# A change to a kernel

A Trainium2 kernel in raw Bass. Each change is traced through the code before it is run; then its result is given, and at the end why.

## The inputs

From the reference program:

~~~python
D_MODEL = 1024
BATCH = 1
SEQ = 256
DEPTH = 1
RET_HEADS = 4
RET_QK_DIM = 64
RET_V_DIM = 128
RET_CHUNK = 128
RET_WIDTH = RET_HEADS * RET_V_DIM
MOBA_HEADS = 8
MOBA_HEAD_DIM = 64
MOBA_WIDTH = MOBA_HEADS * MOBA_HEAD_DIM
MOBA_BLOCK = 256
MOBA_TOPK = 3
MOBA_QBLOCK = 64
REL_BUCKETS = 32
REL_MAX_DIST = 128
D_FF = -(-8 * D_MODEL // (3 * 256)) * 256
MIX_WIDTH = RET_WIDTH + MOBA_WIDTH
IN_COLS = 2 * RET_HEADS * RET_QK_DIM + 2 * RET_WIDTH + 3 * MOBA_WIDTH
EPS = 1e-6
ROPE_BASE = 10000.0
kernel_name = "hybrid_retention_moba_sandwich_block"
_drawn_inputs = setup_inputs
def setup_inputs(seed: int = 0) -> dict:
    key = jax.random.key(seed)
    ks = jax.random.split(key, 12)
    f32 = jnp.float32
    def w(k, shape, fan_in):
        return jax.random.normal(k, shape, f32) * fan_in ** -0.5
    def gain(k):
        return 1.0 + 0.02 * jax.random.normal(k, (DEPTH, D_MODEL), f32)
    return {
        "x": jax.random.normal(ks[0], (BATCH, SEQ, D_MODEL), f32),
        "w_in": w(ks[1], (DEPTH, D_MODEL, IN_COLS), D_MODEL),
        "w_out": w(ks[2], (DEPTH, MIX_WIDTH, D_MODEL), MIX_WIDTH),
        "pre_mix_norm": gain(ks[3]),
        "post_mix_norm": gain(ks[4]),
        "pre_ffn_norm": gain(ks[5]),
        "post_ffn_norm": gain(ks[6]),
        "rel_bias": 0.5 * jax.random.normal(ks[7], (REL_BUCKETS, MOBA_HEADS), f32),
        "w_gate": w(ks[8], (DEPTH, D_MODEL, D_FF), D_MODEL),
        "w_up": w(ks[9], (DEPTH, D_MODEL, D_FF), D_MODEL),
        "w_down": w(ks[10], (DEPTH, D_FF, D_MODEL), D_FF),
    }
def setup_inputs(seed=0):
    import zlib
    import numpy as np
    out = dict(_drawn_inputs(seed))
    spreads = {}
    factors = {'post_mix_norm': 3.484, 'pre_ffn_norm': 3.235, 'post_ffn_norm': 4.753}
    for name, (base, spread) in spreads.items():
        noise = np.random.default_rng([zlib.crc32(name.encode()), seed]).standard_normal(out[name].shape)
        drawn = base * np.exp(spread * noise) if base else spread * noise
        out[name] = __import__('jax').numpy.asarray(drawn.astype(out[name].dtype))
    for name, factor in factors.items():
        out[name] = (out[name] * factor).astype(out[name].dtype)
    return out
~~~

## The kernel

This version passes the check below. Parts that the changes do not touch are left out, as marked.

~~~python
import math
from contextlib import ExitStack
import numpy as np
import concourse.bass as bass
from concourse import mybir
F32 = mybir.dt.float32
F32R = mybir.dt.float32r
BF16 = mybir.dt.bfloat16
ALU = mybir.AluOpType
ACT = mybir.ActivationFunctionType
AX_X = mybir.AxisListType.X
P = 128
D = 1024
S = 256
NT = S // P
NK = D // P
RH, RD, RV = 4, 64, 128
MH, MD = 8, 64
MB = MH * MD // P
IN_COLS = 2 * RH * RD + 2 * RH * RV + 3 * MH * MD
DFF = -(-8 * D // (3 * 256)) * 256
EPS = 1e-6
BUCKETS, MAX_DIST = 32, 128
CW = 512
UNIT = 1024
RQK_COL, RV_COL, RG_COL, MQ_COL, MK_COL, MV_COL = range(6)
ORDER = [MQ_COL, MK_COL, MV_COL, RQK_COL, RV_COL, RG_COL]
NG = IN_COLS // CW
UPG = NK * CW // UNIT
KPU = UNIT // CW
N_IN = NG * UPG
WOUT_K = [4, 5, 6, 7, 0, 1, 2, 3]
N_OUT = len(WOUT_K)
FG = 256
NF = DFF // FG
GU = NK * 2 * FG // UNIT
DN = FG * D // (P * UNIT)
PER = GU + DN
RAW = 6
RING = 8
DRING = 4
HALVED = 4
WARM = 10
LEAD = 4
LO_UNITS = {16: [], 17: [20], 18: [21], 19: [22, 23]}
MASKED = 1e30
REV = 2 * P + S // 2
Q_T, K_T, S0, RQK_T = 6, 9, 10, 18
PT_LAG, PV_LAG = 2, 3
RS_SLOT = {19: [0], 20: [1, 2], 21: [3]}
RS_BANK = [0, 0, 1, 0]
RPV_SLOT = {21: [0, 1], 22: [2, 3]}
EVAC = [17, 21]
XG_U = 22
def backwards(ap):
    *outer, (step, n) = [list(d) for d in ap.ap]
    return bass.AP(ap.tensor, ap.offset + (n - 1) * step, [*outer, [-step, n]])
def hybrid_layer(nc, xt, x, g_post_mix, g_pre_ffn, g_post_ffn, rel_bias,
                 w_in, w_out, w_gu, w_dn, ident_c, rope_c, decay_c, bucket_c, bias_row, out):
    with ExitStack() as ctx:
        def sb(name, shape, dt=F32, scope=ctx):
            return scope.enter_context(nc.sbuf_tensor(name, shape, dt))
        def sem(name):
            return ctx.enter_context(nc.semaphore(name))
# ... lines 65 to 86 left out
        RET_ = 4
        FACTORS = [(what, t) for what in (X_, RET_, MIX_, X1_, F_) for t in range(NT)]
        with ExitStack() as attn:
# ... lines 90 to 94 left out
            erec = sb("erec", [P, NT, MH], scope=attn)
            rms4 = sb("rms4", [P, NT, RH], scope=attn)
            rs4 = sb("rs4", [P, NT, RH], scope=attn)
            with ExitStack() as early:
                qn = sb("qn", [P, NT, CW], scope=early)
                kn = sb("kn", [P, NT, CW], scope=early)
                xT = sb("xT", [P, NK + NK * S], scope=early)
                rel = sb("rel", [BUCKETS + 1, MH], scope=early)
                bucket = sb("bucket", [BUCKETS + 1, REV], scope=early)
                brow = sb("brow", [MH, REV], scope=early)
            with ExitStack() as late:
                rot = sb("rot", [P, NT, CW], scope=late)
                rk = sb("rk", [P, RH // 2, S], scope=late)
                rqz = sb("rqz", [P, RH, S], scope=late)
                rs = sb("rs", [P, RH, 3 * P], scope=late)
                with ExitStack() as mid:
                    bias = sb("bias", [P, MH, S], scope=mid)
                    qT = sb("qT", [P, MB, S], scope=mid)
                    kz = sb("kz", [P, MH, S], scope=mid)
                    pr = sb("pr", [P, 3, 3 * P], scope=mid)
                    pT = sb("pT", [P, 2, 3 * P], scope=mid)
                with ExitStack() as tail:
                    ret = sb("ret", [P, NT, CW], scope=tail)
                    gate = sb("gate", [P, NT, CW], scope=tail)
                    mix = sb("mix", [P, NT, D], scope=tail)
        with ExitStack() as ffn:
            d_hi = sb("d_hi", [P, DRING, UNIT], F32R, scope=ffn)
            d_lo = sb("d_lo", [P, DRING, UNIT], F32R, scope=ffn)
            h_hi = sb("h_hi", [P, NT, DN, P], F32R, scope=ffn)
# ... lines 124 to 128 left out
        bank01 = ctx.enter_context(nc.psum_tensor("bank01", [P, 2, CW], F32))
        bank23 = ctx.enter_context(nc.psum_tensor("bank23", [P, 2, CW], F32))
        bank45 = ctx.enter_context(nc.psum_tensor("bank45", [P, 2, CW], F32))
        bank67 = ctx.enter_context(nc.psum_tensor("bank67", [P, 2, CW], F32))
        pj = [bank01, bank23]
        wk = bank45
        po = bank67
# ... lines 136 to 138 left out
        def pg(g):
            return bank45 if isinstance(g, int) and g == 1 else bank01
        def pt(g):
            return bank01 if isinstance(g, int) and g == 0 else bank45
# ... lines 143 to 159 left out
        rope_loaded = sem("rope_loaded")
# ... lines 161 to 179 left out
        vz_zeroed = sem("vz_zeroed")
        pn_ready = sem("pn_ready")
        ahead_hi = sem("ahead_hi")
        ahead_lo = sem("ahead_lo")
        rv_nat = sem("rv_nat")
        rot_ready = sem("rot_ready")
        gate_ready = sem("gate_ready")
        q_turned = sem("q_turned")
        k_turned = sem("k_turned")
        r_turned = sem("r_turned")
        qT_ready = sem("qT_ready")
        kT_ready = sem("kT_ready")
        kT_odd = sem("kT_odd")
        kz_zeroed = sem("kz_zeroed")
        rqz_zeroed = sem("rqz_zeroed")
        rT_ready = sem("rT_ready")
        s_done = sem("s_done")
        l_ready = sem("l_ready")
        p_ready = sem("p_ready")
        pt_done = sem("pt_done")
        pT_ready = sem("pT_ready")
        pv_done = sem("pv_done")
        rs_done = sem("rs_done")
        rs_ready = sem("rs_ready")
        ro_done = sem("ro_done")
        sq4_done = sem("sq4_done")
# ... lines 206 to 229 left out
        out_stored = sem("out_stored")
        def gu_n(g, s):
            return N_IN + N_OUT + GU + PER * (g - 1) + s
        def dn_n(g, j):
            if isinstance(g, int) and g == NF - 1:
                return N_IN + N_OUT + GU + PER * g + j
            return N_IN + N_OUT + GU + PER * g + GU + j
        assert PER == RAW
        def po_heads(j):
            return po[:, j, :].rearrange("p (n i) -> p n i", i=P)
        def turned_heads(m, j):
            return m[:, 4 + 2 * j:6 + 2 * j, :].rearrange("p b (t i) -> p (b t) i", i=P)
        def gain(k):
            return xT[:, k:k + 1]
        def x_block(k):
            return xT[:, NK + k * S:NK + (k + 1) * S]
        def wait_x_block(eng, k):
            if k == 0:
                eng.wait_ge(xt_first, 16)
            elif k == 1 or k % KPU == 0:
                eng.wait_ge(xt_loaded[k // KPU], 16)
        def wait_raw(eng, n, rounds=0):
            eng.wait_ge(raw_loaded[n % RAW], 16 * rounds + 16 * (n // RAW + 1))
        def wait_factor(eng, what, t):
            eng.wait_ge(rstd_ready, FACTORS.index((what, t)) + 1)
        def wait_projection(eng, group, t):
            if t == 0:
                eng.wait_ge(proj_done, group + 1)
            else:
                eng.wait_ge(w_used, UPG * (group + 1))
        def wait_mixer(eng, t, c):
            if (t, c) == (1, 1):
                eng.wait_ge(w_used, N_IN + N_OUT)
            else:
                eng.wait_ge(wm_done, 2 * t + c + 1)
        def wait_gate_up(eng, g, t):
            if t == 0:
                eng.wait_ge(gu_done, g + 1)
            else:
                eng.wait_ge(w_used, GU * g + (N_IN + N_OUT + GU))
        def wait_down(eng, g, t):
            if t == 0:
                eng.wait_ge(dn_done, g + 1)
            else:
                eng.wait_ge(d_used, DN * g + DN)
        block = ctx.enter_context(nc.Block())
        @block.sync
        def _(sp):
            def load(n, slot, src):
                if not (isinstance(n, int) and n < RAW):
                    sp.wait_ge(lo_ready, n - RAW + 1)
                sp.dma_start(raw[:, slot, :], src).then_inc(raw_loaded[slot], 16)
            def load_x(k0, k1, done):
                a, b = (NK + k0 * S if k0 else 0), NK + k1 * S
                sp.dma_start(xT[:, a:b], xt[:, a:b]).then_inc(done, 16)
            for n in range(N_IN):
# ... lines 286 to 289 left out
                if n < HALVED:
                    for i in range(KPU):
                        sp.dma_start(raw[:, n, i * CW:(i + 1) * CW], w_in[n][:, i * CW:(i + 1) * CW]
                                     ).then_inc(raw_half[n] if i == 0 else raw_loaded[n], 16)
                        if n == 0:
                            load_x(i, i + 1, xt_first if i == 0 else xt_loaded[0])
# ... lines 296 to 302 left out
                if n == 12:
                    sp.dma_start(rope[:, :, :, :], rope_c).then_inc(rope_loaded, 16)
                if n == 15:
                    sp.dma_start(decay[:, :, :], decay_c).then_inc(decay_loaded, 16)
# ... lines 307 to 315 left out
            def group(g, n0):
                for s in range(GU):
                    load(gu_n(g, s), (n0 + s) % RAW, w_gu[GU * g + s])
                for j in range(DN):
                    load(dn_n(g - 1, j), (n0 + GU + j) % RAW, w_dn[DN * (g - 1) + j])
# ... lines 321 to 336 left out
        def _(pool):
            def factor(i):
                what, t = FACTORS[i]
                src = rms4[:, t, :] if what == RET_ else va[:, what, t:t + 1]
                dst = rs4[:, t, :] if what == RET_ else rstd[:, what, t:t + 1]
                pool.wait_ge(var_ready, i + 1)
                pool.tensor_tensor(dst, src, half[:, 0:src.shape[1]], ALU.pow).then_inc(rstd_ready, 1)
            pool.memset(rel[BUCKETS:BUCKETS + 1, :], 1.0).then_inc(rel_one, 1)
            pool.wait_ge(rel_one, 1)
            pool.memset(half[:, :], -0.5).then_inc(half_ready, 1)
            pool.wait_ge(half_ready, 1)
            for odd in range(2):
                rows = slice(64 - 64 * odd, 128 - 64 * odd)
                pool.memset(kz[rows, odd:MH:2, :], 0.0).then_inc(kz_zeroed, 1)
                pool.wait_ge(kz_zeroed, odd + 1)
            for odd in range(2):
                pool.memset(vz[:, :, :, odd, 1 - odd, :], 0.0).then_inc(vz_zeroed, 1)
                pool.wait_ge(vz_zeroed, odd + 1)
            pool.wait_ge(brow_ready, 1)
            pool.dma_start(bias_row, brow[:, :]).then_inc(brow_stored, 16)
            for i in range(NT):
                factor(i)
            pool.wait_ge(brow_stored, 16)
            pool.wait_ge(x_lo, NK)
            pool.dma_start(bias[:, :, :], bass.AP(bias_row.tensor, 0, [[1, P], [REV, MH], [1, S]])
                           ).then_inc(bias_loaded, 16)
            pool.wait_ge(k_turned, NT)
            pool.wait_ge(rstd_ready, NT)
            for odd in range(2):
                rows = slice(64 - 64 * odd, 128 - 64 * odd)
                pool.memset(rqz[rows, odd:RH:2, :], 0.0).then_inc(rqz_zeroed, 1)
                pool.wait_ge(rqz_zeroed, odd + 1)
            for what in (RET_, MIX_):
                for t in range(NT):
                    factor(FACTORS.index((what, t)))
            for c in range(2):
                cols = slice(c * CW, (c + 1) * CW)
                pool.wait_ge(mixn_ready, c + 1)
                pool.tensor_tensor(xs[:, 0, cols], xs[:, 0, cols], mix[:, 0, cols], ALU.add
                                   ).then_inc(x1_ready[0], 1)
# ... lines 377 to 381 left out
        def _(act):
            def hi_in(n):
                wait_raw(act, n)
                if n >= RING:
                    act.wait_ge(w_used, n - RING + 1)
                act.activation(w_hi[:, n % RING, :], raw[:, n % RAW, :], ACT.Copy).then_inc(hi_ready, 1)
            squared = [0]
            def squares(what, t, c, src):
                if squared[0]:
                    act.wait_ge(sq_done, squared[0])
                squared[0] += 1
                act.activation(junk[:, 0:CW], src, ACT.Square, scale=1.0 / math.sqrt(D),
                               accum_out=ms[:, what, t, c:c + 1]).then_inc(sq_done, 1)
            act.dma_start(bucket[:, :], bucket_c).then_inc(rel_loaded, 16)
            act.dma_start(rel[0:BUCKETS, :], rel_bias).then_inc(rel_loaded, 16)
            act.wait_ge(half_ready, 1)
            act.activation(warm[:, :], half[:, :], ACT.Copy).then_inc(warmed, 1)
            for i in range(NK // KPU):
                for k in range(KPU * i, KPU * (i + 1)):
                    if i < HALVED:
# ... lines 402 to 406 left out
                        act.activation(w_hi[:, i, cols], raw[:, i, cols], ACT.Copy
                                       ).then_inc(hi_half if k % KPU == 0 else hi_ready, 1)
                    wait_x_block(act, k)
                    act.activation(a_hi[:, k, :], x_block(k), ACT.Copy, scale=gain(k)).then_inc(x_hi, 1)
            def rows_out(dst, group, scale, done):
                for t in range(NT):
                    wait_projection(act, group, t)
                    act.activation(dst[:, t, :], pj[group % 2][:, t, :], ACT.Copy,
                                   scale=scale(t)).then_inc(done, 1)
            def turned_out(dst, src, turned, done, order=lambda ap: ap):
                for t in range(NT):
                    act.wait_ge(turned, t + 1)
                    act.activation(dst[:, :, t * P:(t + 1) * P],
                                   order(src[:, t, :].rearrange("p (b i) -> p b i", i=P)), ACT.Copy
                                   ).then_inc(done, 1)
            def r_x(t):
                return rstd[:, X_, t:t + 1]
            for u in range(N_IN):
                if 0 <= u - (S0 + 1) < MH:
                    h = u - (S0 + 1)
                    act.wait_ge(l_ready, h + 1)
                    for t, (a, b) in enumerate([(0, P), (P, 3 * P)]):
                        act.activation(pr[:, h % 3, a:b], pr[:, h % 3, a:b], ACT.Exp,
                                       bias=lmin[:, t, h:h + 1], scale=-1.0,
                                       accum_out=esum[:, t, h:h + 1]).then_inc(p_ready, 1)
                if u == Q_T + 1:
                    turned_out(qT, wk, q_turned, qT_ready, order=backwards)
                if u == K_T + 1:
                    for t in range(NT):
                        act.wait_ge(k_turned, t + 1)
                        act.activation(kz[0:64, 0:MH:2, t * P:(t + 1) * P],
                                       wk[0:64, t, :].rearrange("p (b i) -> p b i", i=P), ACT.Copy
                                       ).then_inc(kT_ready, 1)
                if u == UPG:
                    act.wait_ge(nq_ready, 1)
                    wait_factor(act, X_, NT - 1)
                    rows_out(qn, 0, lambda t: nq[:, t:t + 1], q_nat)
                if u == 2 * UPG:
                    rows_out(kn, 1, r_x, k_nat)
                if u == 3 * UPG:
                    for t in range(NT):
                        wait_projection(act, 2, t)
                        src = pj[0][:, t, :].rearrange("p (b a e) -> p b a e", a=2, e=MD)
                        for odd in range(2):
                            act.activation(vz[:, t, :, odd, odd, :], src[:, :, odd, :], ACT.Copy,
                                           scale=r_x(t)).then_inc(v_nat, 1)
                hi_in(u + LEAD)
                if u in EVAC:
                    j = EVAC.index(u)
                    act.wait_ge(pv_done, 4 * j + 4)
                    act.activation(turned_heads(m_hi, j), backwards(po_heads(j)), ACT.Copy
                                   ).then_inc(ahead_hi, 1)
                if u == 0:
                    act.wait_ge(brow_done, 1)
                    act.activation(brow[:, :], wk[0:MH, 0, 0:REV], ACT.Copy).then_inc(brow_ready, 1)
                if u < NT:
                    act.wait_ge(w_used, 1)
                    act.wait_ge(x_loaded[u], 16)
                    for c in range(2):
                        squares(X_, u, c, xs[:, u, c * CW:(c + 1) * CW])
                if u == RQK_T + 1:
                    for t in range(NT):
                        act.wait_ge(r_turned, t + 1)
                        src = bank23[:, t, :].rearrange("p (b i) -> p b i", i=P)
                        toks = slice(t * P, (t + 1) * P)
                        for odd in range(2):
                            rows = slice(64 * odd, 64 * odd + 64)
                            act.activation(rqz[rows, odd:RH:2, toks], src[rows, 0:RH // 2, :], ACT.Copy
                                           ).then_inc(rT_ready, 1)
                        act.activation(rk[:, :, toks], src[:, RH // 2:RH, :], ACT.Copy).then_inc(rT_ready, 1)
                if u == 5 * UPG:
                    rows_out(rv, 4, r_x, rv_nat)
# ... lines 479 to 495 left out
            def mixer_squares(t, c):
                wait_mixer(act, t, c)
                squares(MIX_, t, c, pm[t][:, c, :])
            def a_hi_part(t, c):
                act.wait_ge(hg_turned, 2 * t + c + 1)
                act.activation(a_hi[:, 4 * c:4 * c + 4, t * P:(t + 1) * P],
                               ph[:, c, :].rearrange("p (b i) -> p b i", i=P), ACT.Copy
                               ).then_inc(ahi_ready, 1)
            def x1_squares(t):
                for c in range(2):
                    act.wait_ge(x1_ready[t], c + 1)
                    squares(X1_, t, c, xs[:, t, c * CW:(c + 1) * CW])
# ... lines 508 to 513 left out
            def hi_gu(g, s, g0):
                n0 = gu_n(g0, s)
                wait_raw(act, n0, g - g0)
                a0 = N_IN + N_OUT + GU * g0 + s
                act.wait_ge(w_used, N_IN + N_OUT + GU * g + s - RING + 1)
                act.activation(w_hi[:, a0 % RING, :], raw[:, n0 % RAW, :], ACT.Copy).then_inc(hi_ready, 1)
            def hi_dn(g, j, g0):
                n0 = dn_n(g0, j)
                wait_raw(act, n0, g - g0)
                if not (isinstance(g, int) and DN * g + j < DRING):
                    act.wait_ge(d_used, DN * g + j - DRING + 1)
                act.activation(d_hi[:, (DN * g0 + j) % DRING, :], raw[:, n0 % RAW, :], ACT.Copy
                               ).then_inc(hi_ready, 1)
            def silu(g, t):
                wait_gate_up(act, g, t)
                if not (isinstance(g, int) and g == 0):
                    act.wait_ge(hid_ready[t], g)
                act.activation(sil[:, t, :], pg(g)[:, t, 0:FG], ACT.Silu, scale=rstd[:, X1_, t:t + 1]
                               ).then_inc(sil_ready[t], 1)
            def h_hi_part(g, t):
                act.wait_ge(h_turned[t], g + 1)
                if not (isinstance(g, int) and g == 0):
                    wait_down(act, g - 1, t)
                act.activation(h_hi[:, t, :, :], pt(g)[:, t, 0:FG].rearrange("p (b i) -> p b i", i=P),
                               ACT.Copy).then_inc(hhi_ready[t], 1)
            def group(g, g0, more=True):
                if g0 > 1:
                    h_hi_part(g - 1, 1)
# ... lines 542 to 581 left out
        def _(dve):
            steps = [0]
            def small(ins):
                steps[0] += 1
                ins.then_inc(stat, 1)
                dve.wait_ge(stat, steps[0])
            def lo_in(n):
                dve.wait_ge(hi_ready, n + 1)
                dve.tensor_tensor(w_lo[:, n % RING, :], raw[:, n % RAW, :],
                                  w_hi[:, n % RING, :].bitcast(F32), ALU.subtract).then_inc(lo_ready, 1)
            def factor(what, t, squared):
                dve.wait_ge(sq_done, squared)
                dve.tensor_scalar(va[:, what, t:t + 1], ms[:, what, t, 0:1], ms[:, what, t, 1:2], EPS,
                                  ALU.add, ALU.add).then_inc(var_ready, 1)
            for i in range(NK // KPU):
                for k in range(KPU * i, KPU * (i + 1)):
                    if i < HALVED:
                        cols = slice(k % KPU * CW, (k % KPU + 1) * CW)
                        dve.wait_ge(hi_half if k % KPU == 0 else hi_ready, i + 1)
                        dve.tensor_tensor(w_lo[:, i, cols], raw[:, i, cols], w_hi[:, i, cols].bitcast(F32),
                                          ALU.subtract).then_inc(lo_half if k % KPU == 0 else lo_ready, 1)
                    wait_x_block(dve, k)
                    dve.wait_ge(x_hi, k + 1)
                    dve.scalar_tensor_tensor(out=a_lo[:, k, :], in0=x_block(k), scalar=gain(k),
                                             in1=a_hi[:, k, :].bitcast(F32), op0=ALU.mult,
                                             op1=ALU.subtract).then_inc(x_lo, 1)
            def rotary(t):
                half = RD // 2
                r = rstd[:, X_, t:t + 1]
                src = pj[1][:, t, :].rearrange("p (n d) -> p n d", d=half)
                halves = pj[1][:, t, :].rearrange("p (n a d) -> p n a d", a=2, d=half)
                turned = rot_b[:, :].rearrange("p (n a d) -> p n a d", a=2, d=half)
                def table(i, n):
                    return rope[:, t, i:i + 1, :].broadcast_to([P, n, half])
                wait_projection(dve, 3, t)
                dve.scalar_tensor_tensor(out=rot[:, t, :].rearrange("p (n d) -> p n d", d=half), in0=src,
                                         scalar=r, in1=table(0, 4 * RH), op0=ALU.mult, op1=ALU.mult)
                dve.scalar_tensor_tensor(out=turned[:, :, 0, :], in0=halves[:, :, 1, :], scalar=r,
                                         in1=table(2, 2 * RH), op0=ALU.mult, op1=ALU.mult)
                small(dve.scalar_tensor_tensor(out=turned[:, :, 1, :], in0=halves[:, :, 0, :], scalar=r,
                                               in1=table(1, 2 * RH), op0=ALU.mult, op1=ALU.mult))
                dve.tensor_tensor(rot[:, t, :], rot[:, t, :], rot_b[:, :], ALU.add).then_inc(rot_ready, 1)
                dve.wait_ge(rot_ready, t + 1)
            def logits(h):
                dve.wait_ge(s_done, h + 1)
                if h >= 3:
                    dve.wait_ge(pt_done, h - 2)
                for t, (a, b) in enumerate([(0, P), (P, 3 * P)]):
                    ins = dve.tensor_tensor_reduce(out=pr[:, h % 3, a:b], in0=wk[:, 0, a:b],
                                                   in1=bias[:, h, P - t * P:S], scale=1.0,
                                                   scalar=3.0e38, op0=ALU.add, op1=ALU.min,
                                                   accum_out=lmin[:, t, h:h + 1])
                ins.then_inc(l_ready, 1)
            for u in range(N_IN):
                if u == K_T:
                    for t in range(NT):
                        dve.wait_ge(k_turned, t + 1)
                        dve.tensor_copy(kz[64:P, 1:MH:2, t * P:(t + 1) * P],
                                        wk[64:P, t, :].rearrange("p (b i) -> p b i", i=P)
                                        ).then_inc(kT_odd, 1)
                if 0 <= u - (S0 + 1) < MH:
                    if u == S0 + 1:
                        dve.wait_ge(bias_loaded, 16)
                    logits(u - (S0 + 1))
                if 0 <= u - (S0 + PT_LAG + 1) < MH:
                    h = u - (S0 + PT_LAG + 1)
                    dve.wait_ge(pt_done, h + 1)
                    if h >= 2:
                        dve.wait_ge(pv_done, h - 1)
                    dve.tensor_copy(pT[:, h % 2, :], wk[:, 1, 0:3 * P]).then_inc(pT_ready, 1)
                if 0 <= u - (S0 + 1) < MH:
                    h = u - (S0 + 1)
                    dve.wait_ge(p_ready, NT * (h + 1))
                    small(dve.reciprocal(erec[:, :, h:h + 1], esum[:, :, h:h + 1]))
                    for t, (a, b) in enumerate([(0, P), (P, 3 * P)]):
                        dve.tensor_scalar(pr[:, h % 3, a:b], pr[:, h % 3, a:b], erec[:, t, h:h + 1], None,
                                          ALU.mult).then_inc(pn_ready, 1)
                if u == 4 * UPG:
                    dve.wait_ge(rope_loaded, 16)
                    rotary(0)
                if u == 4 * UPG + 1:
                    rotary(1)
                if u <= S0 + PT_LAG + MH:
                    for n in LO_UNITS.get(u, [u + LEAD]):
                        lo_in(n)
                if u < NT:
                    factor(X_, u, 2 * u + 2)
                if u == NT:
                    wait_factor(dve, X_, NT - 1)
                    dve.tensor_scalar(nq[:, :], rstd[:, X_, :], -1.0 / math.sqrt(MD), None, ALU.mult
                                      ).then_inc(nq_ready, 1)
                for h in RS_SLOT.get(u - 1, []):
                    if h == 0:
                        dve.wait_ge(decay_loaded, 16)
                    dve.wait_ge(rs_done, h + 1)
                    dve.tensor_tensor(rs[:, h, :], wk[:, RS_BANK[h], 0:3 * P], decay[:, h, :], ALU.mult
                                      ).then_inc(rs_ready, 1)
                if u > S0 + PT_LAG + MH:
                    lo_in(u + LEAD)
                if u in EVAC:
                    j = EVAC.index(u)
                    dve.wait_ge(ahead_hi, j + 1)
                    dve.tensor_tensor(turned_heads(m_lo, j), backwards(po_heads(j)),
                                      turned_heads(m_hi, j).bitcast(F32), ALU.subtract
                                      ).then_inc(ahead_lo, 1)
                if u == XG_U:
                    dve.wait_ge(gp_loaded, 16)
                    dve.wait_ge(pv_done, MH)
                    for t in range(NT):
                        dve.wait_ge(x_loaded[t], 16)
# ... lines 692 to 747 left out
            def a_lo_part(t, c):
                dve.wait_ge(ahi_ready, 2 * t + c + 1)
                dve.tensor_tensor(a_lo[:, 4 * c:4 * c + 4, t * P:(t + 1) * P],
                                  ph[:, c, :].rearrange("p (b i) -> p b i", i=P),
                                  a_hi[:, 4 * c:4 * c + 4, t * P:(t + 1) * P].bitcast(F32), ALU.subtract
                                  ).then_inc(alo_ready, 1)
            def residual(t):
                for c in range(2):
                    cols = slice(c * CW, (c + 1) * CW)
                    dve.scalar_tensor_tensor(out=mix[:, t, cols], in0=pm[t][:, c, :],
                                             scalar=rstd[:, MIX_, t:t + 1], in1=gm[:, cols],
                                             op0=ALU.mult, op1=ALU.mult).then_inc(mixn_ready, 1)
# ... lines 760 to 762 left out
            def lo_gu(g, s, g0):
                n0 = gu_n(g0, s)
                slot = (N_IN + N_OUT + GU * g0 + s) % RING
                dve.wait_ge(hi_ready, gu_n(g, s) + 1)
                dve.tensor_tensor(w_lo[:, slot, :], raw[:, n0 % RAW, :], w_hi[:, slot, :].bitcast(F32),
                                  ALU.subtract).then_inc(lo_ready, 1)
            def lo_dn(g, j, g0):
                n0 = dn_n(g0, j)
                slot = (DN * g0 + j) % DRING
                dve.wait_ge(hi_ready, dn_n(g, j) + 1)
                dve.tensor_tensor(d_lo[:, slot, :], raw[:, n0 % RAW, :], d_hi[:, slot, :].bitcast(F32),
                                  ALU.subtract).then_inc(lo_ready, 1)
            def hidden(g, t):
                dve.wait_ge(sil_ready[t], g + 1)
                if not (isinstance(g, int) and g == 0):
                    dve.wait_ge(h_turned[t], g)
                dve.scalar_tensor_tensor(out=hid[:, t, :], in0=pg(g)[:, t, FG:2 * FG],
                                         scalar=rstd[:, X1_, t:t + 1], in1=sil[:, t, :],
                                         op0=ALU.mult, op1=ALU.mult).then_inc(hid_ready[t], 1)
            def h_lo_part(g, t):
                dve.wait_ge(hhi_ready[t], g + 1)
                dve.tensor_tensor(h_lo[:, t, :, :], pt(g)[:, t, 0:FG].rearrange("p (b i) -> p b i", i=P),
                                  h_hi[:, t, :, :].bitcast(F32), ALU.subtract).then_inc(hlo_ready[t], 1)
            def group(g, g0, more=True):
                if g0 > 1:
                    h_lo_part(g - 1, 1)
# ... lines 789 to 845 left out
        def _(pe):
            def product(acc, hi, lo, wh, wl, first, last):
                pe.matmul(acc, hi, wh, start=first, stop=False)
                pe.matmul(acc, hi, wl, start=False, stop=False)
                return pe.matmul(acc, lo, wh, start=False, stop=last)
            def tile(t):
                return slice(t * P, (t + 1) * P)
            def turn(dst, src, blocks, done):
                for b in range(blocks):
                    ins = pe.transpose(dst[:, b * P:(b + 1) * P], src[:, b * P:(b + 1) * P], ident[:, :])
                ins.then_inc(done, 1)
            ones = nc.const_aps.tensor(1.0, (P, CW), BF16)
            for _ in range(WARM):
                pe.matmul(bank67[:, 0, :], ones[:, 0:P], ones, start=True, stop=True)
            def bias_row_product():
                pe.wait_ge(rel_one, 1)
                pe.wait_ge(rel_loaded, 32)
                pe.matmul(wk[0:MH, 0, 0:REV], rel[:, :], bucket[:, :], start=True, stop=True
                          ).then_inc(brow_done, 1)
            def first_unit(u):
                for i in range(KPU):
                    k, cols = KPU * u + i, slice(i * CW, (i + 1) * CW)
                    pe.wait_ge(hi_half if i == 0 else hi_ready, u + 1)
                    pe.wait_ge(x_hi, k + 1)
                    for t in range(NT):
                        pe.matmul(pj[0][:, t, :], a_hi[:, k, tile(t)], w_hi[:, u, cols],
                                  start=(k == 0), stop=False)
                    pe.wait_ge(lo_half if i == 0 else lo_ready, u + 1)
                    for t in range(NT):
                        pe.matmul(pj[0][:, t, :], a_hi[:, k, tile(t)], w_lo[:, u, cols],
                                  start=False, stop=False)
                    pe.wait_ge(x_lo, k + 1)
                    for t in range(NT):
                        ins = pe.matmul(pj[0][:, t, :], a_lo[:, k, tile(t)], w_hi[:, u, cols],
                                        start=False, stop=(k == NK - 1))
                        if t == 0 and k == NK - 1:
                            ins.then_inc(proj_done, 1)
                    if k == 0:
                        bias_row_product()
                ins.then_inc(w_used, 1)
            for u in range(N_IN):
                g, s = divmod(u, UPG)
# ... lines 888 to 891 left out
                for t in range(0 if u < HALVED else NT):
# ... lines 893 to 901 left out
                    for i in range(KPU):
# ... lines 903 to 905 left out
                        ins = product(pj[g % 2][:, t, :], a_hi[:, k, tile(t)], a_lo[:, k, tile(t)],
                                      w_hi[:, u % RING, i * CW:(i + 1) * CW],
                                      w_lo[:, u % RING, i * CW:(i + 1) * CW],
                                      first=(k == 0), last=(k == NK - 1))
                    if s == UPG - 1 and t == 0:
                        ins.then_inc(proj_done, 1)
                if u >= HALVED:
                    ins.then_inc(w_used, 1)
                if u == Q_T:
                    pe.wait_ge(ident_loaded, 16)
                    pe.wait_ge(brow_ready, 1)
                    for t in range(NT):
                        pe.wait_ge(q_nat, t + 1)
                        turn(wk[:, t, :], qn[:, t, :], MB, q_turned)
                if u == K_T:
                    for t in range(NT):
                        pe.wait_ge(k_nat, t + 1)
                        pe.wait_ge(qT_ready, t + 1)
                        turn(wk[:, t, :], kn[:, t, :], MB, k_turned)
                if 0 <= u - S0 < MH:
                    h = u - S0
                    b = h // 2
                    if h == 0:
                        pe.wait_ge(kz_zeroed, 2)
                        pe.wait_ge(kT_ready, NT)
                        pe.wait_ge(kT_odd, NT)
                    else:
                        pe.wait_ge(l_ready, h)
                    pe.matmul(wk[:, 0, 0:P], qT[:, b, tile(0)], kz[:, h, tile(0)], start=True, stop=True)
                    pe.matmul(wk[:, 0, P:3 * P], qT[:, b, tile(1)], kz[:, h, :],
                              start=True, stop=True).then_inc(s_done, 1)
                if 0 <= u - (S0 + PT_LAG) < MH:
                    h = u - (S0 + PT_LAG)
                    pe.wait_ge(pn_ready, NT * (h + 1))
                    if h > 0:
                        pe.wait_ge(pT_ready, h)
                    turn(wk[:, 1, :], pr[:, h % 3, :], 3, pt_done)
                if 0 <= u - (S0 + PV_LAG) < MH:
                    h = u - (S0 + PV_LAG)
                    pe.wait_ge(pT_ready, h + 1)
                    if h == 0:
                        pe.wait_ge(vz_zeroed, 2)
                        pe.wait_ge(v_nat, 2 * NT)
                    acc = po[:, h // 4, h // 2 % 2 * S:(h // 2 % 2 + 1) * S]
                    pe.matmul(acc, xg[:, 0, h * P:(h + 1) * P], pT[:, h % 2, 0:2 * P],
                              start=(h % 2 == 0), stop=False)
                    pe.matmul(acc[:, P:S], xg[:, 1, h * P:(h + 1) * P], pT[:, h % 2, 2 * P:3 * P],
                              start=False, stop=(h % 2 == 1)).then_inc(pv_done, 1)
                if u == RQK_T:
                    for t in range(NT):
                        pe.wait_ge(rot_ready, t + 1)
                        turn(bank23[:, t, :], rot[:, t, :], 4, r_turned)
                for h in RS_SLOT.get(u, []):
                    b = h // 2
                    if h == 0:
                        pe.wait_ge(rqz_zeroed, 2)
                        pe.wait_ge(rT_ready, 3 * NT)
                        pe.wait_ge(l_ready, MH)
                    elif h == 2:
                        pe.wait_ge(pT_ready, MH)
                    else:
                        pe.wait_ge(rs_ready, 1 if h == 1 else 2)
                    pe.matmul(wk[:, RS_BANK[h], 0:2 * P], rk[:, b, tile(0)], rqz[:, h, :],
                              start=True, stop=True)
                    pe.matmul(wk[:, RS_BANK[h], 2 * P:3 * P], rk[:, b, tile(1)],
                              rqz[:, h, tile(1)], start=True, stop=True).then_inc(rs_done, 1)
                for h in RPV_SLOT.get(u, []):
                    cols = slice(h * RV, (h + 1) * RV)
                    if h == 0:
                        pe.wait_ge(rv_nat, NT)
                    pe.wait_ge(rs_ready, h + 1)
                    pe.matmul(ro[:, 0, cols], rs[:, h, 0:P], rv[:, 0, cols], start=True, stop=True)
                    pe.matmul(ro[:, 1, cols], rs[:, h, P:2 * P], rv[:, 0, cols], start=True, stop=False)
                    pe.matmul(ro[:, 1, cols], rs[:, h, 2 * P:3 * P], rv[:, 1, cols],
                              start=False, stop=True).then_inc(ro_done, 1)
            def mixer(t, part, c, between=None):
                for i in range(4 * part, 4 * part + 4):
                    k, n = WOUT_K[i], N_IN + i
                    if t == 0:
                        pe.wait_ge(lo_ready, n + 1)
                    ins = product(pm[t][:, c, :], m_hi[:, k, tile(t)], m_lo[:, k, tile(t)],
                                  w_hi[:, n % RING, c * CW:(c + 1) * CW],
                                  w_lo[:, n % RING, c * CW:(c + 1) * CW],
                                  first=(i == 0), last=(i == N_OUT - 1))
                    if t == 1 and c == 1:
                        ins.then_inc(w_used, 1)
                    if between and i == 4 * part + 1:
                        between()
                return ins
            for t, b in ((0, 1), (1, 0)):
                if t == 0:
                    pe.wait_ge(ahead_lo, 2)
                else:
                    pe.wait_ge(gate_ready, NT)
                for c in range(2):
                    mixer(t, 0, c)
                pe.wait_ge(mix_ready, t + 1)
                turn(wk[:, b, :], mix[:, t, 0:CW], 4, mix_turned)
            pe.wait_ge(mlo_ready, 1)
            for c in range(2):
                mixer(0, 1, c).then_inc(wm_done, 1)
            pe.wait_ge(mlo_ready, NT)
            def turn_scaled(t, c):
                pe.wait_ge(hg_ready, 2 * t + c + 1)
                if t == 1:
                    pe.wait_ge(alo_ready, c + 1)
                turn(ph[:, c, :], xg[:, t, c * CW:(c + 1) * CW], 4, hg_turned)
            mixer(1, 1, 0).then_inc(wm_done, 1)
            mixer(1, 1, 1, between=lambda: turn_scaled(0, 0))
            turn_scaled(0, 1)
            def gate_up(g, t, g0, hook=None):
                if not (isinstance(g, int) and g <= 1):
                    pe.wait_ge(hid_ready[t], g)
                for s in range(GU):
                    a0 = N_IN + N_OUT + GU * g0 + s
                    if t == 0:
                        pe.wait_ge(lo_ready, (gu_n(g, s) if g0 else N_IN + N_OUT + s) + 1)
                    for i in range(KPU):
                        k = KPU * s + i
# ... lines 1025 to 1030 left out
                    if t == 1:
                        ins.then_inc(w_used, 1)
                    elif s == GU - 1:
                        ins.then_inc(gu_done, 1)
                    if hook:
                        hook(s)
            def turn_hidden(g, t):
                pe.wait_ge(hid_ready[t], g + 1)
                if not (isinstance(g, int) and g == 0):
                    pe.wait_ge(hlo_ready[t], g)
                turn(pt(g)[:, t, :], hid[:, t, :], DN, h_turned[t])
            def down(g, t, g0, last=False):
# ... lines 1043 to 1045 left out
                for c in range(2):
                    for j in range(DN):
# ... lines 1048 to 1054 left out
                        if t == 1 and c == 1 and not last:
                            ins.then_inc(d_used, 1)
                    if last:
                        ins.then_inc(f_done, 1)
                if t == 0 and not last:
                    ins.then_inc(dn_done, 1)
            def first_hidden(s):
                if s == 1:
                    for t in range(NT):
                        turn_hidden(0, t)
            def group(g, g0):
                for t in range(NT):
                    gate_up(g, t, g0, hook=first_hidden if g0 == 1 and t == 1 else None)
                down(g - 1, 0, g0 - 1)
                for t in range(NT):
                    turn_hidden(g, t)
                down(g - 1, 1, g0 - 1)
            def scaled_hook(s):
                if s >= 2:
                    turn_scaled(1, s - 2)
# ... lines 1075 to 1083 left out
def _bucket(n):
    exact = BUCKETS // 2
    far = exact + (np.log(np.maximum(n, 1).astype(np.float32) / np.float32(exact))
                   / np.float32(math.log(MAX_DIST / exact)) * np.float32(BUCKETS - exact)).astype(np.int32)
    return np.where(n < exact, n, np.minimum(far, BUCKETS - 1))
# ... lines 1089 to 1107 left out
    def a(name):
        return np.asarray(i[name])
# ... lines 1110 to 1126 left out
def kernel(**inputs):
    import concourse.bacc as bacc
    from concourse.bass_utils import run_bass_kernel_spmd
    arrays = {k: np.ascontiguousarray(v) for k, v in {**_laid_out(inputs), **_constants()}.items()}
    nc = bacc.Bacc("TRN2", target_bir_lowering=False, num_devices=1)
    args = {k: nc.dram_tensor(f"in_{k}", v.shape, mybir.dt.from_np(v.dtype), kind="ExternalInput").ap()
            for k, v in arrays.items()}
    args["bias_row"] = nc.dram_tensor("bias_row", (MH, REV), F32, kind="Internal").ap()
    args["out"] = nc.dram_tensor("out", (S, D), F32, kind="ExternalOutput").ap()
    hybrid_layer(nc, **args)
    r = run_bass_kernel_spmd(nc, [{f"in_{k}": v for k, v in arrays.items()}], core_ids=[0])
    return r.results[0]["out"].reshape(1, S, D)
~~~

## The check

Each version is built for the chip and then run in the instruction-level simulator with its race detector on. The run must end, and the outputs must be finite and agree with the reference within bounds. A version can fail by a data race, a semaphore race, a deadlock, NaN or inf, wrong values, a read of memory that it has not written, or a refusal by the build. The simulator fills memory that was never written with NaN and refuses most reads of bytes that still belong to an earlier tile.

## Change 1, to the kernel above

~~~diff
--- before.py
+++ after.py
@@ -42,7 +42,7 @@
 HALVED = 4
 WARM = 10
 LEAD = 4
-LO_UNITS = {16: [], 17: [20], 18: [21], 19: [22, 23]}
+LO_UNITS = {16: [], 17: [], 18: [20, 21], 19: [22, 23]}
 MASKED = 1e30
 REV = 2 * P + S // 2
 Q_T, K_T, S0, RQK_T = 6, 9, 10, 18
@@ -50,7 +50,8 @@
 RS_SLOT = {19: [0], 20: [1, 2], 21: [3]}
 RS_BANK = [0, 0, 1, 0]
 RPV_SLOT = {21: [0, 1], 22: [2, 3]}
-EVAC = [17, 21]
+PAIR_U = [10, 12, 14, 16]
+EVAC = [15, 17, 19, 21]
 XG_U = 22
 def backwards(ap):
     *outer, (step, n) = [list(d) for d in ap.ap]
@@ -110,7 +111,7 @@
                 with ExitStack() as mid:
                     bias = sb("bias", [P, MH, S], scope=mid)
                     qT = sb("qT", [P, MB, S], scope=mid)
-                    kz = sb("kz", [P, MH, S], scope=mid)
+                    kT = sb("kT", [P, MB, S], scope=mid)
                     pr = sb("pr", [P, 3, 3 * P], scope=mid)
                     pT = sb("pT", [P, 2, 3 * P], scope=mid)
                 with ExitStack() as tail:
@@ -190,7 +191,6 @@
         qT_ready = sem("qT_ready")
         kT_ready = sem("kT_ready")
         kT_odd = sem("kT_odd")
-        kz_zeroed = sem("kz_zeroed")
         rqz_zeroed = sem("rqz_zeroed")
         rT_ready = sem("rT_ready")
         s_done = sem("s_done")
@@ -236,9 +236,9 @@
             return N_IN + N_OUT + GU + PER * g + GU + j
         assert PER == RAW
         def po_heads(j):
-            return po[:, j, :].rearrange("p (n i) -> p n i", i=P)
+            return po[:, 0, j % 2 * S:(j % 2 + 1) * S].rearrange("p (n i) -> p n i", i=P)
         def turned_heads(m, j):
-            return m[:, 4 + 2 * j:6 + 2 * j, :].rearrange("p b (t i) -> p (b t) i", i=P)
+            return m[:, 4 + j, :].rearrange("p (t i) -> p t i", i=P)
         def gain(k):
             return xT[:, k:k + 1]
         def x_block(k):
@@ -346,10 +346,6 @@
             pool.memset(half[:, :], -0.5).then_inc(half_ready, 1)
             pool.wait_ge(half_ready, 1)
             for odd in range(2):
-                rows = slice(64 - 64 * odd, 128 - 64 * odd)
-                pool.memset(kz[rows, odd:MH:2, :], 0.0).then_inc(kz_zeroed, 1)
-                pool.wait_ge(kz_zeroed, odd + 1)
-            for odd in range(2):
                 pool.memset(vz[:, :, :, odd, 1 - odd, :], 0.0).then_inc(vz_zeroed, 1)
                 pool.wait_ge(vz_zeroed, odd + 1)
             pool.wait_ge(brow_ready, 1)
@@ -432,11 +428,9 @@
                 if u == Q_T + 1:
                     turned_out(qT, wk, q_turned, qT_ready, order=backwards)
                 if u == K_T + 1:
-                    for t in range(NT):
-                        act.wait_ge(k_turned, t + 1)
-                        act.activation(kz[0:64, 0:MH:2, t * P:(t + 1) * P],
-                                       wk[0:64, t, :].rearrange("p (b i) -> p b i", i=P), ACT.Copy
-                                       ).then_inc(kT_ready, 1)
+                    act.wait_ge(k_turned, 1)
+                    act.activation(kT[:, :, 0:P], wk[:, 0, :].rearrange("p (b i) -> p b i", i=P), ACT.Copy
+                                   ).then_inc(kT_ready, 1)
                 if u == UPG:
                     act.wait_ge(nq_ready, 1)
                     wait_factor(act, X_, NT - 1)
@@ -453,7 +447,7 @@
                 hi_in(u + LEAD)
                 if u in EVAC:
                     j = EVAC.index(u)
-                    act.wait_ge(pv_done, 4 * j + 4)
+                    act.wait_ge(pv_done, 2 * j + 2)
                     act.activation(turned_heads(m_hi, j), backwards(po_heads(j)), ACT.Copy
                                    ).then_inc(ahead_hi, 1)
                 if u == 0:
@@ -627,28 +621,32 @@
                 if h >= 3:
                     dve.wait_ge(pt_done, h - 2)
                 for t, (a, b) in enumerate([(0, P), (P, 3 * P)]):
-                    ins = dve.tensor_tensor_reduce(out=pr[:, h % 3, a:b], in0=wk[:, 0, a:b],
+                    ins = dve.tensor_tensor_reduce(out=pr[:, h % 3, a:b], in0=wk[:, h % 2, a:b],
                                                    in1=bias[:, h, P - t * P:S], scale=1.0,
                                                    scalar=3.0e38, op0=ALU.add, op1=ALU.min,
                                                    accum_out=lmin[:, t, h:h + 1])
                 ins.then_inc(l_ready, 1)
             for u in range(N_IN):
                 if u == K_T:
-                    for t in range(NT):
-                        dve.wait_ge(k_turned, t + 1)
-                        dve.tensor_copy(kz[64:P, 1:MH:2, t * P:(t + 1) * P],
-                                        wk[64:P, t, :].rearrange("p (b i) -> p b i", i=P)
-                                        ).then_inc(kT_odd, 1)
-                if 0 <= u - (S0 + 1) < MH:
+                    dve.wait_ge(k_turned, NT)
+                    dve.tensor_copy(kT[:, :, P:S], wk[:, 1, :].rearrange("p (b i) -> p b i", i=P)
+                                    ).then_inc(kT_odd, 1)
+                if u - 1 in PAIR_U:
                     if u == S0 + 1:
                         dve.wait_ge(bias_loaded, 16)
-                    logits(u - (S0 + 1))
+                    logits(u - 1 - S0)
+                    logits(u - S0)
                 if 0 <= u - (S0 + PT_LAG + 1) < MH:
                     h = u - (S0 + PT_LAG + 1)
                     dve.wait_ge(pt_done, h + 1)
                     if h >= 2:
                         dve.wait_ge(pv_done, h - 1)
-                    dve.tensor_copy(pT[:, h % 2, :], wk[:, 1, 0:3 * P]).then_inc(pT_ready, 1)
+                    dve.tensor_copy(pT[:, h % 2, :], po[:, 1, 0:3 * P]).then_inc(pT_ready, 1)
+                if u == 4 * UPG:
+                    dve.wait_ge(rope_loaded, 16)
+                    rotary(0)
+                if u == 4 * UPG + 1:
+                    rotary(1)
                 if 0 <= u - (S0 + 1) < MH:
                     h = u - (S0 + 1)
                     dve.wait_ge(p_ready, NT * (h + 1))
@@ -656,11 +654,6 @@
                     for t, (a, b) in enumerate([(0, P), (P, 3 * P)]):
                         dve.tensor_scalar(pr[:, h % 3, a:b], pr[:, h % 3, a:b], erec[:, t, h:h + 1], None,
                                           ALU.mult).then_inc(pn_ready, 1)
-                if u == 4 * UPG:
-                    dve.wait_ge(rope_loaded, 16)
-                    rotary(0)
-                if u == 4 * UPG + 1:
-                    rotary(1)
                 if u <= S0 + PT_LAG + MH:
                     for n in LO_UNITS.get(u, [u + LEAD]):
                         lo_in(n)
@@ -922,31 +915,36 @@
                         pe.wait_ge(k_nat, t + 1)
                         pe.wait_ge(qT_ready, t + 1)
                         turn(wk[:, t, :], kn[:, t, :], MB, k_turned)
-                if 0 <= u - S0 < MH:
-                    h = u - S0
-                    b = h // 2
-                    if h == 0:
-                        pe.wait_ge(kz_zeroed, 2)
-                        pe.wait_ge(kT_ready, NT)
-                        pe.wait_ge(kT_odd, NT)
+                if u in PAIR_U:
+                    b = PAIR_U.index(u)
+                    if b == 0:
+                        pe.wait_ge(kT_ready, 1)
+                        pe.wait_ge(kT_odd, 1)
                     else:
-                        pe.wait_ge(l_ready, h)
-                    pe.matmul(wk[:, 0, 0:P], qT[:, b, tile(0)], kz[:, h, tile(0)], start=True, stop=True)
-                    pe.matmul(wk[:, 0, P:3 * P], qT[:, b, tile(1)], kz[:, h, :],
-                              start=True, stop=True).then_inc(s_done, 1)
+                        pe.wait_ge(l_ready, 2 * b)
+                    for t, keys in enumerate([slice(0, P), slice(0, S)]):
+                        cols = slice(t * P, (2 * t + 1) * P)
+                        for odd in range(2):
+                            rows = slice(64 * odd, 64 * odd + 64)
+                            ins = pe.matmul(wk[:, odd, cols], qT[rows, b, tile(t)], kT[rows, b, keys],
+                                            start=True, stop=True)
+                            if t == 1:
+                                ins.then_inc(s_done, 1)
                 if 0 <= u - (S0 + PT_LAG) < MH:
                     h = u - (S0 + PT_LAG)
                     pe.wait_ge(pn_ready, NT * (h + 1))
                     if h > 0:
                         pe.wait_ge(pT_ready, h)
-                    turn(wk[:, 1, :], pr[:, h % 3, :], 3, pt_done)
+                    turn(po[:, 1, :], pr[:, h % 3, :], 3, pt_done)
                 if 0 <= u - (S0 + PV_LAG) < MH:
                     h = u - (S0 + PV_LAG)
                     pe.wait_ge(pT_ready, h + 1)
                     if h == 0:
                         pe.wait_ge(vz_zeroed, 2)
                         pe.wait_ge(v_nat, 2 * NT)
-                    acc = po[:, h // 4, h // 2 % 2 * S:(h // 2 % 2 + 1) * S]
+                    if h % 2 == 0 and h >= 4:
+                        pe.wait_ge(ahead_lo, h // 2 - 1)
+                    acc = po[:, 0, h // 2 % 2 * S:(h // 2 % 2 + 1) * S]
                     pe.matmul(acc, xg[:, 0, h * P:(h + 1) * P], pT[:, h % 2, 0:2 * P],
                               start=(h % 2 == 0), stop=False)
                     pe.matmul(acc[:, P:S], xg[:, 1, h * P:(h + 1) * P], pT[:, h % 2, 2 * P:3 * P],
@@ -962,7 +960,7 @@
                         pe.wait_ge(rT_ready, 3 * NT)
                         pe.wait_ge(l_ready, MH)
                     elif h == 2:
-                        pe.wait_ge(pT_ready, MH)
+                        pe.wait_ge(rs_ready, 1)
                     else:
                         pe.wait_ge(rs_ready, 1 if h == 1 else 2)
                     pe.matmul(wk[:, RS_BANK[h], 0:2 * P], rk[:, b, tile(0)], rqz[:, h, :],
@@ -994,7 +992,7 @@
                 return ins
             for t, b in ((0, 1), (1, 0)):
                 if t == 0:
-                    pe.wait_ge(ahead_lo, 2)
+                    pe.wait_ge(ahead_lo, MB)
                 else:
                     pe.wait_ge(gate_ready, NT)
                 for c in range(2):
~~~

### Trace

1. Hunks in order.
- `LO_UNITS`: the low halves of units 20 and 21 both move to DVE u=18.
- `PAIR_U = [10, 12, 14, 16]` is new, and `EVAC` becomes `[15, 17, 19, 21]`.
- `kz` [P,8,256] becomes `kT` [P,4,256] in scope `mid`; `kz_zeroed` and its memsets go.
- `po_heads(j)` reads a 256-column half of po bank 0; `turned_heads` covers one block.
- The K evacuation is split: ACT takes wk bank 0, DVE takes bank 1.
- ACT's EVAC waits for `pv_done` 2j+2.
- `logits` reads wk bank h%2, two heads per call site.
- The pT copy reads po bank 1, and `rotary` moves ahead of the normalisation.
- PE writes scores in pairs by row halves, turns pr into po bank 1, and runs PV in po bank 0 with an `ahead_lo` wait for h=4 and h=6.
- RS h=2 waits for `rs_ready` 1, and the mixer waits for `ahead_lo` MB=4.

2. Space and aliasing. `late` takes 4096+2048+4096+6144 = 16384 bytes. In `mid`, bias is at 16384, qT at 24576, kT at 28672..32768, pr up to 37376 and pT up to 40448. `tail` is ret 16384, gate 20480 and mix 24576..32768. Mix now lies over qT and kT exactly, and pr and pT lie above it. The early buffers end near 19008. The new kT, pr and pT positions therefore touch no early buffer, and the total of `late` and `mid` shrinks by 4096 bytes.

3. Is kT fully written before PE reads it? ACT writes `kT[:, :, 0:P]` after `k_turned` 1, from bank 4. DVE writes `kT[:, :, P:S]` after `k_turned` 2, from bank 5. PE at u=10 waits for `kT_ready` 1 and `kT_odd` 1. All 256 columns of all partitions are covered. While ACT may be reading bank 4, PE writes only bank 5 of `wk`.

4. Score matmuls. For t=0, cols is 0:128; for t=1, cols is 128:384 with 256 keys. Rows 0:64 are head 2b and rows 64:128 are head 2b+1, which matches the old placement of kz. K=64 at starts 0 and 64 is legal. Do different row tiles write one bank? Odd selects bank 4 or 5, so the two row tiles have separate banks, as the Trainium skill requires when it states that different row tiles may not access one bank at the same time. Reuse at b=1 waits for `l_ready` 2, after both banks have been read.

5. pr slots. logits(3) at DVE u=13 waits for `pt_done` 1, given by PE u=12. logits(5) at u=15 waits for 3, given at u=14. logits(7) at u=17 waits for 5, given at u=16. PE u=16 turns h=4, which needs `pn_ready` 10 from DVE u=15. No cycle appears.

6. po bank 1. The turn of h waits for `pT_ready` h, so h=1 overwrites only after copy 0. PV writes bank 0 of po, which is apart from the DVE copy. The warm-up matmuls use bank 0 only and are earlier on PE.

7. PV flags. h=0 starts columns 0:256 and h=1 ends them; h=2 starts columns 256:512. That start clears the bits of the whole bank, but pair 0 is complete, so its data remain. h=4 restarts half 0, and again no group is open. Values are kept.

8. Are the halves safe against reuse? h=4 (u=17) waits for `ahead_lo` 1, given by DVE u=15 after ACT u=15. h=6 (u=19) waits for `ahead_lo` 2, from u=17. EVAC needs `pv_done` 2, 4, 6, 8 from PE u=14, 16, 18, 20. By address every overwrite is ordered, and the waits have no cycle.

9. By bank, is the other half quiet during an evacuation? ACT at u=15 waits for `pv_done` 2 and reads po bank 0, columns 0:256. PE at u=15 runs PV for h=2 into `po[:, 0, 256:512]`, the same 2 KiB bank on all partitions. Its new wait has the condition `h >= 4`, so h=2 waits only for `pT_ready` 3.
DVE gives `pT_ready` 3 early in u=15, before its own EVAC code and with no wait on ACT's `ahead_hi`. The other waits in front are `pn_ready` 8 (DVE u=14) and `lo_ready` at or below 19, all earlier. ACT's read follows exp(4), which needs `l_ready` 5 from the same DVE u=15. Nothing on either side orders the ACT read with PE's h=2 write.

10. Does the pattern recur? EVAC 1 at u=17 has ACT reading columns 256:512 after `pv_done` 4. PE h=4 waits for `ahead_lo` 1 and `pT_ready` 5, then writes columns 0:256. DVE posts `pT_ready` 5 before its EVAC at u=17, so this is again unordered. At u=19, h=6 waits for `ahead_lo` 2 while evacuation 2 needs only `pv_done` 6, with the same result. PV h=3 is different: `pT_ready` 4 comes from DVE u=16, behind DVE's evacuation 0. The old kernel kept heads 0..3 and 4..7 in separate banks.

11. Is disjointness of columns enough? The Trainium skill says that a TensorE write and a ScalarE access to one bank and 32-partition quadrant collide whatever the address, giving wrong reads and an error, and that guarding must be by bank. Both accesses here span all four quadrants.

12. Remaining hunks. RS h=2 into wk bank 1: logits(7) was its last reader, and PE has already waited for `l_ready` 8 at u=19. Units: lo 20 and 21 at DVE u=18 need `hi_ready` 22 from ACT u=17, and PE u=20 comes later; load 26 waits for `lo_ready` 21 and is not needed before then. rotary(1) needs `w_used` 16, from PE u=15. The definitions of pm and ph are left out; the mixer follows `ahead_lo` 4, and PE waited for `pT_ready` 8 at u=20, so both banks of po are drained.

13. Weighing. Values, aliasing, slots and waits hold by address. The one fault is the shared bank of po between PE's PV of the next pair and ACT's evacuation of the previous one, first met at u=15 and repeated twice. It is missing from the ordering graph, though whether it overlaps in time depends on the schedule. The forecast is a PSUM bank conflict reported as a race; the chance of a pass is that the detector looks only at overlapping bytes or that timing keeps them apart.

Verdict before the run: it fails with a data race (chance of passing: 24 in 100).

### Result

The version failed with a data race.

~~~text
PsumBankConflict: PSUM bank conflict (core 0): PE WRITE(bank67) and the earlier Activation READ(bank67) both use PSUM bank 6, partitions 0-31, and nothing orders them: the earlier instruction is Activation instruction #62 and engine PE is only synchronized with Activation instructions through #58.
Prior Instruction I-483 : ACT Activation wait:S[pv_done]>=2 out=[dt.float32r@m_hi_set+1024:[[2048, 128], [1, 256]]] in=[dt.float32@bank67_set+127:[[1024, 128], [128, 2], [-1, 128]], 0, 1, 0] func=ActivationFunctionType.Copy  update:S[ahead_hi]++1
Current Instruction I-1599 :  PE Matmult wait:S[pT_ready]>=3 out=[dt.float32@bank67_set+256:[[1024, 128], [1, 256]]] in=[dt.float32@pT_set:[[768, 128], [1, 256]], dt.float32@xg_set+256:[[2048, 128], [1, 128]]] start_tensor_calc=True stop_tensor_calc=False tile_size=(128, 128) tile_position=(0, 0) 
~~~

## Trying a fix

Step 9 found it: the Activation read after `pv_done` 2 is evacuation 0, the Matmult at bank67+256 after `pT_ready` 3 is h=2, both in bank 6. Each pair's first PV must wait for the preceding evacuation's `ahead_lo`, which also covers step 10's repeats.

~~~diff
--- before.py
+++ after.py
@@ -943,6 +943,6 @@
                         pe.wait_ge(vz_zeroed, 2)
                         pe.wait_ge(v_nat, 2 * NT)
-                    if h % 2 == 0 and h >= 4:
-                        pe.wait_ge(ahead_lo, h // 2 - 1)
+                    if h % 2 == 0 and h >= 2:
+                        pe.wait_ge(ahead_lo, h // 2)
                     acc = po[:, 0, h // 2 % 2 * S:(h // 2 % 2 + 1) * S]
                     pe.matmul(acc, xg[:, 0, h * P:(h + 1) * P], pT[:, h % 2, 0:2 * P],
~~~

Heads 2, 4 and 6 now wait for `ahead_lo` 1, 2 and 3, after both readers of the bank. These counts come from DVE u=15, 17 and 19, whose evacuations need only `pv_done` 2, 4 and 6 from PE u=14, 16 and 18, so no cycle closes. No space changes. A later fault in the parts after u=15, which the stopped run may not have reached, is the remaining risk; a pass is likely. Chance of passing: 86 in 100.

The patched version passed the check.

The pass confirms that the `ahead_lo` waits remove the reported conflict and bring in no deadlock; the patched version was not run on a chip. The patch cures the fault. It gives up the overlap of each evacuation with the first PV of the next pair, and keeps the rest of the change. Another place to mend is `acc` with `po_heads`, two banks again, but the turns then have to leave `po[:, 1, :]`.

## Why change 1 failed

The deciding rule is the PSUM page's of the Trainium skill: guard by bank × quadrant, not by address. Before the change the layout did that: the first evacuation read one bank of `po` after heads 0 to 3, while heads 4 to 7 wrote the other, so no wait was needed. A chip would be harmed if the two overlap in time: the page measured the collision error at disjoint columns too, and says that colliding readers mostly get wrong data.

The trace in hindsight. The forecast was right. Step 9 decided it and step 11 supplied the bank rule. Two side details are false, and nothing in the verdict rests on them. Step 1 says that the low halves of units 20 and 21 both move to DVE u=18, but unit 21 was already there and only unit 20 moves. Step 2 ends the early buffers near 19008, but the printed shapes add up to 4096+4096+8224+32+1536+1536 = 19520 bytes, which is still below kT at 28672. The result settles step 13's doubt whether the detector looks only at overlapping bytes: it does not.

The failing run stopped at the first conflict, so it did not show the recurrences of step 10 at u=17 and u=19. The trace also has an omission: DVE's subtraction reads `po_heads(0)` at u=15, after `pT_ready` 3, so it too was unordered with the h=2 write. The patched version orders all of these, because `ahead_lo` is posted by that subtraction. Step 12 left the definitions of `pm` and `ph` open, and nothing in the verdict rests on them.

To carry over. When a change packs accumulators that are evacuated at different times into one PSUM bank, check each evacuation read against every matmul write to that bank in the same 32-partition quadrants, disjoint columns included. A reuse wait that protects only the same columns, such as `h >= 4` here, leaves the neighbouring half unordered.
